# A change to a kernel

A Trainium2 kernel in Tile. Each change is traced through the code before it is run; then its result is given, and at the end why.

## The inputs

From the reference program:

~~~python
D_MODEL = 1024
BATCH = 1
SEQ = 256
DEPTH = 2
CTX_LEN = 256
GRID_W = 64
N_MIXERS = 2
N_HEADS = 8
HEAD_DIM = 64
V_DIM = 2 * HEAD_DIM
QK_WIDTH = N_HEADS * 2 * HEAD_DIM
V_WIDTH = N_HEADS * V_DIM
ROPE_THETA = 10000.0
ROPE_PAIRS = HEAD_DIM // 4
N_FOURIER_GROUPS = 4
FOURIER_GROUP = D_MODEL // N_FOURIER_GROUPS
D_FF = 2816
N_MOD = 9
Q_BLOCK = 128
EPS = 1e-6
N_ATTN_LAYERS = (DEPTH + N_MIXERS - 1) // N_MIXERS
N_FOURIER_LAYERS = DEPTH // N_MIXERS
kernel_name = "hybrid_diffattn_fnet_macaron_dit_block"
_drawn_inputs = setup_inputs
def setup_inputs(seed: int = 0) -> dict:
    key = jax.random.key(seed)
    ks = jax.random.split(key, 24)
    nrm = jax.random.normal
    f32 = jnp.float32
    NA, NF = N_ATTN_LAYERS, N_FOURIER_LAYERS
    return {
        "x": nrm(ks[0], (BATCH, SEQ, D_MODEL), f32),
        "c": nrm(ks[1], (BATCH, D_MODEL), f32),
        "ctx": nrm(ks[2], (BATCH, CTX_LEN, D_MODEL), f32),
        "c_ctx": nrm(ks[3], (D_MODEL,), f32),
        "norm_g": 1.0 + 0.05 * nrm(ks[4], (DEPTH, 3, D_MODEL), f32),
        "w_mod": 0.5 * nrm(ks[5], (DEPTH, D_MODEL, N_MOD * D_MODEL), f32) * D_MODEL ** -0.5,
        "b_mod": 0.01 * nrm(ks[6], (DEPTH, N_MOD * D_MODEL), f32),
        "ffn1_w_gu": nrm(ks[7], (DEPTH, D_MODEL, 2 * D_FF), f32) * D_MODEL ** -0.5,
        "ffn1_w_d": nrm(ks[8], (DEPTH, D_FF, D_MODEL), f32) * D_FF ** -0.5,
        "ffn2_w_gu": nrm(ks[9], (DEPTH, D_MODEL, 2 * D_FF), f32) * D_MODEL ** -0.5,
        "ffn2_w_d": nrm(ks[10], (DEPTH, D_FF, D_MODEL), f32) * D_FF ** -0.5,
        "attn_w_qkv": nrm(ks[11], (NA, D_MODEL, 2 * QK_WIDTH + V_WIDTH), f32) * D_MODEL ** -0.5,
        "attn_w_o": nrm(ks[12], (NA, V_WIDTH, D_MODEL), f32) * V_WIDTH ** -0.5,
        "attn_q_g": 1.0 + 0.05 * nrm(ks[13], (NA, HEAD_DIM), f32),
        "attn_k_g": 1.0 + 0.05 * nrm(ks[14], (NA, HEAD_DIM), f32),
        "attn_lam_q1": 0.1 * nrm(ks[15], (NA, HEAD_DIM), f32),
        "attn_lam_k1": 0.1 * nrm(ks[16], (NA, HEAD_DIM), f32),
        "attn_lam_q2": 0.1 * nrm(ks[17], (NA, HEAD_DIM), f32),
        "attn_lam_k2": 0.1 * nrm(ks[18], (NA, HEAD_DIM), f32),
        "attn_sub_g": 1.0 + 0.05 * nrm(ks[19], (NA, V_DIM), f32),
        "fourier_w": nrm(ks[20], (NF, D_MODEL, D_MODEL), f32) * D_MODEL ** -0.5,
    }
def setup_inputs(seed=0):
    import zlib
    import numpy as np
    out = dict(_drawn_inputs(seed))
    spreads = {}
    factors = {'norm_g': 2.694,
     'b_mod': 3.318,
     'attn_q_g': 8.0,
     'attn_k_g': 8.0,
     'attn_lam_q1': 6.559,
     'attn_lam_k1': 8.0,
     'attn_lam_q2': 6.974,
     'attn_lam_k2': 8.0,
     'attn_sub_g': 4.837}
    for name, (base, spread) in spreads.items():
        noise = np.random.default_rng([zlib.crc32(name.encode()), seed]).standard_normal(out[name].shape)
        drawn = base * np.exp(spread * noise) if base else spread * noise
        out[name] = __import__('jax').numpy.asarray(drawn.astype(out[name].dtype))
    for name, factor in factors.items():
        out[name] = (out[name] * factor).astype(out[name].dtype)
    return out
~~~

## The kernel

This version passes the check below.

~~~python
from contextlib import ExitStack, contextmanager, nullcontext
import concourse.bass as bass
import concourse.tile as tile
from concourse import mybir
from concourse.masks import make_identity
from concourse._compat import with_exitstack
F32 = mybir.dt.float32
F32R = mybir.dt.float32r
I32 = mybir.dt.int32
AF = mybir.ActivationFunctionType
ALU = mybir.AluOpType
AX = mybir.AxisListType
P = 128
D = 1024
KT = D // P
NT = 256
DFF = 2816
JT = DFF // P
JH = JT // 2
NH = 8
HD = 64
EPS = 1e-6
LAMBDA_INIT = 0.8 - 0.6 * 1.0
SLICES = ((0, 6), (6, 12), (12, 17), (17, 22))
ADA_SPLIT = 4
ROOM_GU0 = 5.6
ROOM_D0 = 2.2
ROOM1 = 0.75
AHEAD = 60
NFIRST = 3
ABUFS = 2
URGENT = 200
PE_ORDER = False
QPIECES = 2
MORE1 = dict(raw=1, whi=1, wlo=1)
MORE2 = dict(raw=1, whi=1, wlo=1)
TSIM = True
C_COND = 0
C_NG = C_COND + 2 * KT
C_BM = C_NG + 6 * KT
C_SG = C_BM + 2 * 72
C_END = C_SG + 1
R_QG, R_KG, R_LQ1, R_LK1, R_LQ2, R_LK2 = range(0, 6 * HD, HD)
T_COS = 0
T_SIN = T_COS + 2 * HD
T_FD = T_SIN + 2 * HD
NFD = 258
T_TD = T_FD + 2 * NFD
T_END = T_TD + 2 * 3 * NT
@with_exitstack
def tile_kernel(ctx: ExitStack, tc, xyT, small, rows, tables, w_mod0, w_mod, w_gu, w_d0, w_d, w_qkv, w_o, w_f, out):
    nc = tc.nc
    V, S, G, PE = nc.vector, nc.scalar, nc.gpsimd, nc.tensor
    const = ctx.enter_context(tc.tile_pool(name="const", bufs=1))
    raws = ctx.enter_context(tc.tile_pool(name="raws", bufs=3))
    whi = ctx.enter_context(tc.tile_pool(name="whi", bufs=2))
    wlo = ctx.enter_context(tc.tile_pool(name="wlo", bufs=2))
    work = ctx.enter_context(tc.tile_pool(name="work", bufs=2))
    tiny = ctx.enter_context(tc.tile_pool(name="tiny", bufs=4))
    psA = ctx.enter_context(tc.tile_pool(name="psA", bufs=2, space=bass.MemoryType.PSUM))
    psB = ctx.enter_context(tc.tile_pool(name="psB", bufs=2, space=bass.MemoryType.PSUM))
    psC = ctx.enter_context(tc.tile_pool(name="psC", bufs=2, space=bass.MemoryType.PSUM))
    def pB(name):
        return psB.tile([P, 512], F32, tag="psB", name=name)
    def pC(name):
        return psC.tile([P, 512], F32, tag="psC", name=name)
    def pA(name):
        return psA.tile([P, 2, 512], F32, tag="psA", name=name)
    def split(hi, lo, src):
        S.copy(hi, src)
        V.tensor_sub(lo, src, hi.bitcast(F32))
    class Ring:
        def __init__(self, pool, tag, dtype):
            self.base, self.tag, self.dtype = [pool] * pool_bufs[tag], tag, dtype
            self.extra, self.i = [], 0
        def tile(self, name):
            slots = self.base + self.extra
            pool = slots[self.i % len(slots)]
            self.i += 1
            return pool.tile([P, 2048], self.dtype, tag=self.tag, name=f"{self.tag}_{name}")
    pool_bufs = {"raw": 3, "whi": 2, "wlo": 2}
    rings = {"raw": Ring(raws, "raw", F32), "whi": Ring(whi, "whi", F32R), "wlo": Ring(wlo, "wlo", F32R)}
    @contextmanager
    def more_buffers(name, **counts):
        with ExitStack() as st:
            for tag, n in counts.items():
                pool = st.enter_context(tc.tile_pool(name=f"{name}_{tag}", bufs=n))
                rings[tag].extra = [pool] * n
            yield
            for tag in counts:
                rings[tag].extra = []
    def unit(ap, cols, name, pieces=1):
        with tc.high_priority(offset=AHEAD):
            raw = rings["raw"].tile(name)
            nc.sync.dma_start(raw[:, :cols], ap)
            hi, lo = rings["whi"].tile(name), rings["wlo"].tile(name)
            for i in range(pieces):
                c = slice(i * cols // pieces, (i + 1) * cols // pieces)
                split(hi[:, c], lo[:, c], raw[:, c])
        return hi, lo
    def mm3(ps, sh, sl, mh, ml, start, stop):
        PE.matmul(ps, sh, mh, start=start, stop=False)
        PE.matmul(ps, sh, ml, start=False, stop=False)
        PE.matmul(ps, sl, mh, start=False, stop=stop)
    def rsqrt(y, v, t):
        V.tensor_scalar(y.bitcast(I32), v.bitcast(I32), -0.5, 1597463007.0, op0=ALU.mult, op1=ALU.add)
        for _ in range(3):
            V.tensor_mul(t, y, y)
            V.scalar_tensor_tensor(t, t, -0.5, v, op0=ALU.mult, op1=ALU.mult)
            V.scalar_tensor_tensor(y, t, 1.5, y, op0=ALU.add, op1=ALU.mult)
    sm = const.tile([P, C_END], F32, name="sm")
    nc.sync.dma_start(sm, small)
    xy = const.tile([P, KT, 2 * NT], F32, name="xy")
    for i in range(4):
        S.dma_start(xy[:, 2 * i:2 * i + 2], xyT[:, 2 * i:2 * i + 2])
    ident = const.tile([P, P], F32, name="ident")
    make_identity(nc, ident)
    rw = const.tile([P, 2 * HD], F32, name="rw")
    G.dma_start(rw, rows[:, :2 * HD].partition_broadcast(P))
    ones = const.tile([P, P], F32, name="ones")
    V.memset(ones, 1.0)
    cs = const.tile([P, KT, 2], F32, name="cs")
    S.activation(cs, sm[:, C_COND:C_NG].rearrange("p (s k) -> p k s", s=2), AF.Silu)
    mod = const.tile([P, 2, 2, 9, KT], F32, name="mod")
    amul = const.tile([P, 2, 2, 3, KT], F32, name="amul")
    def first_products(dt, spool):
        raw = rings["raw"].tile(f"m0{dt}")
        nc.sync.dma_start(raw, w_mod0[dt])
        ps = pA(f"psr{dt}")[:, 0]
        for k in range(KT):
            PE.matmul(ps[:2, :256], cs[:, k, :], raw[:, k * 256:(k + 1) * 256], start=k == 0, stop=k == KT - 1)
        row = spool.tile([P, 256], F32, tag="row", name=f"mrow{dt}", bufs=4)
        S.copy(row[:2, :256], ps[:2, :256])
        return row
    def first_columns(dt, row):
        pt = pC(f"pst{dt}")
        for m in range(2):
            PE.matmul(pt[:, 2 * m:2 * m + 2], row[:2, m * P:(m + 1) * P], ident[:2, :2], start=True, stop=True)
        first_finish(dt, pt[:, 0:4].rearrange("p (m s) -> p m s", m=2))
    def first_finish(dt, col):
        for m in range(2):
            c = C_BM + m * KT + dt
            V.tensor_scalar_add(mod[:, 0, :, m, dt], col[:, m], sm[:, c:c + 1])
        c = C_NG + dt
        V.tensor_scalar(amul[:, 0, :, 0, dt], mod[:, 0, :, 1, dt], 1.0, sm[:, c:c + 1], op0=ALU.add, op1=ALU.mult)
    def products(w, c, out_col, pool):
        junk = pool.tile([P, D], F32, tag="junk", name="junk")
        V.scalar_tensor_tensor(junk, w, 1.0, c, op0=ALU.mult, op1=ALU.mult, accum_out=out_col)
    def conditions(pool, name):
        sb = pool.tile([P, 2, D], F32, name=name)
        nc.sync.dma_start(sb, rows[:, 6 * HD:].rearrange("o (s d) -> o s d", s=2).partition_broadcast(P))
        S.activation(sb, sb, AF.Silu)
        return sb
    def ada_steps(pool, sb, todo):
        sb = sb()
        for layer, m, streams in todo:
            col = tiny.tile([P, 2, KT], F32, tag="mcols", name=f"mcols_{layer}_{m}", bufs=2)
            for q in range(4):
                raw = rings["raw"].tile(f"m{layer}{m}{q}")
                nc.sync.dma_start(raw, w_mod[layer * 9 + m - 2, q])
                for i in range(2):
                    dt = 2 * q + i
                    for s in range(streams):
                        products(raw[:, i * D:(i + 1) * D], sb[:, s], col[:, s, dt:dt + 1], pool)
                if q == 3:
                    w = m // 3
                    b0 = C_BM + layer * 72 + m * KT
                    for s in range(streams):
                        V.tensor_add(mod[:, layer, s, m], col[:, s], sm[:, b0:b0 + KT])
                        if m % 3 == 1:
                            g0 = C_NG + (layer * 3 + w) * KT
                            V.scalar_tensor_tensor(amul[:, layer, s, w], mod[:, layer, s, m], 1.0, sm[:, g0:g0 + KT],
                                                   op0=ALU.add, op1=ALU.mult)
                        elif m % 3 == 2 and w != 1:
                            V.tensor_scalar_mul(mod[:, layer, s, m], mod[:, layer, s, m], 0.5)
                yield 2.3 * streams
    def sumsq(acc, dt, sl, eng=G):
        if dt == 0:
            S.activation(acc[:, sl], xy[:, dt, sl], AF.Square)
        else:
            sq = work.tile([P, 512], F32, tag="sq", name="sq")
            S.activation(sq[:, sl], xy[:, dt, sl], AF.Square)
            eng.tensor_add(acc[:, sl], acc[:, sl], sq[:, sl])
    def rstd_cols(acc, sl, name):
        nt = NT // P
        ps = pB(f"ss_{name}")
        for t in range(nt):
            PE.matmul(ps[:, t:t + 1], acc[:, sl.start + t * P:sl.start + (t + 1) * P], ones[:, 0:1],
                      start=True, stop=True)
        v = tiny.tile([P, nt], F32, tag="nv", name=f"nv_{name}", bufs=2)
        t_ = tiny.tile([P, nt], F32, tag="nt", name=f"nt_{name}", bufs=2)
        rc = tiny.tile([P, nt], F32, tag="rc", name=f"rc_{name}", bufs=2)
        V.tensor_scalar(v, ps[:, :nt], 1.0 / D, EPS, op0=ALU.mult, op1=ALU.add)
        rsqrt(rc, v, t_)
        return rc
    def finish_rstd(acc, sl, name):
        with tc.high_priority(offset=URGENT):
            return finish_rstd_(acc, sl, name)
    def finish_rstd_(acc, sl, name):
        rc = rstd_cols(acc, sl, name)
        ps = pB(f"rb_{name}")
        for t in range(NT // P):
            PE.matmul(ps[:, t * P:(t + 1) * P], rc[:, t:t + 1].to_broadcast([P, P]), ident, start=True, stop=True)
        r = work.tile([P, NT], F32, tag="rstd", name=f"rstd_{name}", bufs=2)
        S.copy(r, ps[:, :NT])
        return r
    def new_acc(name):
        return work.tile([P, 512], F32, tag="ssacc", name=f"ssacc_{name}", bufs=1)
    SX, SY = slice(0, NT), slice(NT, 2 * NT)
    xop_hi = const.tile([P, KT, 2 * NT], F32R, name="xop_hi")
    xop_lo = const.tile([P, KT, 2 * NT], F32R, name="xop_lo")
    def modulated(layer, w, s, r, dt):
        sl = (SX, SY)[s]
        h = work.tile([P, 512], F32, tag="hh", name="hmod")
        sh = mod[:, layer, s, 3 * w, dt:dt + 1]
        V.scalar_tensor_tensor(h[:, :NT], xy[:, dt, sl], amul[:, layer, s, w, dt:dt + 1], r, op0=ALU.mult, op1=ALU.mult)
        S.activation(xop_hi[:, dt, sl], h[:, :NT], AF.Identity, bias=sh)
        V.scalar_tensor_tensor(xop_lo[:, dt, sl], h[:, :NT], sh, xop_hi[:, dt, sl].bitcast(F32),
                               op0=ALU.add, op1=ALU.subtract)
    def scaled_shift(layer, w):
        sh = mod[:, layer, 0, 3 * w].unsqueeze(2).to_broadcast([P, KT, 2])
        split(xop_hi[:, :, NT:NT + 2], xop_lo[:, :, NT:NT + 2], sh)
    def scaled(layer, w, dt):
        a = amul[:, layer, 0, w, dt:dt + 1]
        S.activation(xop_hi[:, dt, :NT], xy[:, dt, :NT], AF.Copy, scale=a)
        V.scalar_tensor_tensor(xop_lo[:, dt, :NT], xy[:, dt, :NT], a, xop_hi[:, dt, :NT].bitcast(F32),
                               op0=ALU.mult, op1=ALU.subtract)
    def gate_up(layer, f, j, n, rstd, h_hi, h_lo, jj, fpool):
        nn = n if rstd is None else NT + 2
        hi, lo = unit(w_gu[layer, f, j], 2048, f"gu{layer}{f}{j}")
        ps = pA(f"gu_{layer}_{f}_{j}")
        for part in range(2):
            for k in range(KT):
                c = k * 256 + part * P
                mm3(ps[:, part, :nn], hi[:, c:c + P], lo[:, c:c + P], xop_hi[:, k, :nn], xop_lo[:, k, :nn],
                    k == 0, k == KT - 1)
        sg = work.tile([P, 512], F32, tag="sg", name="sg")
        h = work.tile([P, 512], F32, tag="hh", name="hh")
        if rstd is None:
            S.activation(sg[:, :n], ps[:, 0, :n], AF.Silu)
            V.tensor_mul(h[:, :n], sg[:, :n], ps[:, 1, :n])
        else:
            shw = tiny.tile([P, 2], F32, tag="shw", name="shw")
            S.copy(shw, ps[:, :, NT])
            gu = fpool.tile([P, 2, NT], F32, tag="gus", name="gus", bufs=2)
            V.tensor_mul(gu, ps[:, :, :NT], rstd.unsqueeze(1).to_broadcast([P, 2, NT]))
            S.activation(sg[:, :n], gu[:, 0, :], AF.Silu, bias=shw[:, 0:1])
            V.scalar_tensor_tensor(h[:, :n], gu[:, 1, :], shw[:, 1:2], sg[:, :n], op0=ALU.add, op1=ALU.mult)
        split(h_hi[:, jj, :], h_lo[:, jj, :], h[:, :n])
    def down(layer, f, dt, sl, hi, lo, c0, h_hi, h_lo, cnt):
        n = sl.stop - sl.start
        ps = (pB, pC)[dt % 2](f"dn_{layer}_{f}_{dt}_{sl.start}")
        for jj in range(cnt):
            c = c0 + jj * P
            mm3(ps[:, :n], hi[:, c:c + P], lo[:, c:c + P], h_hi[:, jj, sl], h_lo[:, jj, sl], jj == 0, jj == cnt - 1)
        for s in range(2):
            so = (SX, SY)[s]
            if sl.start <= so.start and so.stop <= sl.stop:
                V.scalar_tensor_tensor(xy[:, dt, so], ps[:, so.start - sl.start:so.stop - sl.start],
                                       mod[:, layer, s, 6 * f + 2, dt:dt + 1], xy[:, dt, so],
                                       op0=ALU.mult, op1=ALU.add)
    def ffn(layer, f, rstd, fpool, after, step):
        for half in range(2):
            h_hi = fpool.tile([P, JH, NT], F32R, tag="h_hi", name=f"h_hi_{layer}_{f}_{half}")
            h_lo = fpool.tile([P, JH, NT], F32R, tag="h_lo", name=f"h_lo_{layer}_{f}_{half}")
            for jj in range(JH):
                gate_up(layer, f, half * JH + jj, NT, rstd, h_hi, h_lo, jj, fpool)
                if half + jj > 1:
                    step(ROOM1)
            for dt in range(KT):
                hi, lo = unit(w_d[layer * 2 + f - 1, half, dt], JH * P, f"d{layer}{f}{half}{dt}")
                down(layer, f, dt, SX, hi, lo, 0, h_hi, h_lo, JH)
                if half == 1:
                    after(dt)
                step(ROOM1)
    class Steps:
        def __init__(self, gen):
            self.gen, self.due = gen, 0.0
        def __call__(self, room):
            self.due += room
            while self.due > 0:
                cost = next(self.gen, None)
                if cost is None:
                    return
                self.due -= cost
        def rest(self):
            for _ in self.gen:
                pass
    acc = new_acc("l0f0")
    with tc.tile_pool(name="start", bufs=1) as spool, more_buffers("x0", raw=2):
        xr = spool.tile([P, KT, 2 * NT], F32, name="xr")
        rows_ = {dt: first_products(dt, spool) for dt in range(NFIRST)}
        for i in range(KT):
            sumsq(acc, i, slice(0, 2 * NT), V)
        for s, sl in enumerate((SX, SY)):
            r0 = finish_rstd(acc, sl, f"l0f0{s}")
            V.tensor_mul(xr[:, :, sl], xy[:, :, sl], r0.unsqueeze(1).to_broadcast([P, KT, NT]))
        for dt in range(KT):
            if NFIRST <= dt + 2 < KT:
                rows_[dt + 2] = first_products(dt + 2, spool)
            first_columns(dt, rows_[dt])
            h = work.tile([P, 512], F32, tag="hh", name="hmod")
            for s, sl in enumerate((SX, SY)):
                V.tensor_scalar(h[:, sl], xr[:, dt, sl], amul[:, 0, s, 0, dt:dt + 1], mod[:, 0, s, 0, dt:dt + 1],
                                op0=ALU.mult, op1=ALU.add)
            split(xop_hi[:, dt], xop_lo[:, dt], h)
    acc = new_acc("l0a")
    with more_buffers("x1", **MORE1), tc.tile_pool(name="f00", bufs=1) as fpool, \
            tc.tile_pool(name="ada0", bufs=1) as apool:
        steps = Steps(ada_steps(apool, lambda: conditions(apool, "sb1"), [(0, m, 2) for m in (2, 3, 4)] + [(0, m, 1) for m in (5, 6, 7, 8)]
                                + [(1, m, 1) for m in range(0, ADA_SPLIT)]))
        for i, (a, b) in enumerate(SLICES):
            cnt = b - a
            h_hi = fpool.tile([P, 6, 2 * NT], F32R, tag="h_hi", name=f"h_hi_0{i}")
            h_lo = fpool.tile([P, 6, 2 * NT], F32R, tag="h_lo", name=f"h_lo_0{i}")
            for jj in range(cnt):
                gate_up(0, 0, a + jj, 2 * NT, None, h_hi, h_lo, jj, fpool)
                if a + jj > 0:
                    steps(ROOM_GU0)
            last = i == len(SLICES) - 1
            units = []
            for u in range(4):
                cols = 2 * cnt * P
                src = w_d0[u, 2 * P * a * P:2 * P * b * P].rearrange("(p c) -> p c", p=P)
                units.append(unit(src, cols, f"d0{i}{u}"))
                if last and u == 2:
                    continue
                for sl in ((SY, SX) if last and u == 3 else (slice(0, 2 * NT),)):
                    for uu in ((2, 3) if last and u == 3 else (u,)):
                        hi, lo = units[uu]
                        for d2 in range(2):
                            dt = 2 * uu + d2
                            down(0, 0, dt, sl, hi, lo, d2 * cnt * P, h_hi, h_lo, cnt)
                            if last:
                                sumsq(acc, dt, sl)
                    if last and u == 3:
                        r1 = finish_rstd(acc, sl, f"l0a{sl.start}")
                        for dt in range(KT):
                            modulated(0, 1, sl.start // NT, r1, dt)
                if not last:
                    steps(ROOM_D0)
        steps.rest()
    with tc.tile_pool(name="att", bufs=1) as ap1, tc.tile_pool(name="att2", bufs=2) as ap2:
        tb = work.tile([P, 512], F32, tag="sg", name="tb")
        G.dma_start(tb[:, :T_FD], tables[:, :T_FD])
        G.dma_start(tb[:, T_FD:], rows[:, 2 * HD:6 * HD].partition_broadcast(P))
        lt = tiny.tile([P, 2], F32, tag="lt", name="lt", bufs=2)
        for i, (a, b) in enumerate(((R_LQ1, R_LK1), (R_LQ2, R_LK2))):
            pr = work.tile([P, 512], F32, tag="hh", name="lam_pr")
            a, b = (T_FD - 2 * HD + c for c in (a, b))
            V.tensor_mul(pr[:, :HD], tb[:, a:a + HD], tb[:, b:b + HD])
            V.reduce_sum(lt[:, i:i + 1], pr[:, :HD], axis=AX.X)
        le = tiny.tile([P, 2], F32, tag="le", name="le", bufs=2)
        S.activation(le, lt, AF.Exp)
        nlam = tiny.tile([P, 1], F32, tag="lam", name="nlam", bufs=1)
        V.scalar_tensor_tensor(nlam, le[:, 1:2], -LAMBDA_INIT, le[:, 0:1], op0=ALU.add, op1=ALU.subtract)
        sgl = tiny.tile([P, 1], F32, tag="sgl", name="sgl", bufs=1)
        V.tensor_scalar_mul(sgl, sm[:, C_SG:C_SG + 1], 1.0 - LAMBDA_INIT)
        rt = ap1.tile([P, 2, 2, 2, HD], F32, name="rt")
        for i, gcol in enumerate((R_QG, R_KG)):
            gv = rw[:, gcol:gcol + HD]
            g4 = gv.rearrange("p (a b e) -> p a b e", a=2, b=2)
            for t in range(2):
                V.tensor_mul(rt[:, i, 0, t], tb[:, T_COS + t * HD:T_COS + (t + 1) * HD], gv)
                sn = tb[:, T_SIN + t * HD:T_SIN + (t + 1) * HD].rearrange("p (a b e) -> p a b e", a=2, b=2)
                o4 = rt[:, i, 1, t].rearrange("p (a b e) -> p a b e", a=2, b=2)
                for b in range(2):
                    V.tensor_mul(o4[:, :, b, :], sn[:, :, b, :], g4[:, :, 1 - b, :])
        def project(c, toks, evac):
            hi, lo = unit(w_qkv[c], 2048, f"qkv{c}", QPIECES)
            for b in range(len(toks) // 2):
                ps = pC(f"pj_{c}{b}").rearrange("p (t n) -> p t n", t=2)
                for i in range(2):
                    t = toks[2 * b + i]
                    tsl = slice(t * P, (t + 1) * P)
                    for k in range(KT):
                        wh, wl = hi[:, k * 256:(k + 1) * 256], lo[:, k * 256:(k + 1) * 256]
                        xh, xl = xop_hi[:, k, tsl], xop_lo[:, k, tsl]
                        PE.matmul(ps[:, i], xh, wh, start=k == 0, stop=False)
                        PE.matmul(ps[:, i], xh, wl, start=False, stop=False)
                        PE.matmul(ps[:, i], xl, wh, start=False, stop=k == KT - 1)
                    if i == 1:
                        evac(b, ps)
                    yield
        def head_scale(ps, mean, name):
            v = tiny.tile([P, 8], F32, tag="qv", name=f"qv{name}")
            r = tiny.tile([P, 8], F32, tag="qr", name=f"qr{name}")
            t_ = tiny.tile([P, 8], F32, tag="qt", name=f"qt{name}")
            sq = work.tile([P, 512], F32, tag="sq", name="qsq")
            S.activation(sq, ps.rearrange("p t n -> p (t n)"), AF.Square)
            V.reduce_sum(v, sq.rearrange("p (c e) -> p c e", e=HD), axis=AX.X)
            V.tensor_scalar(v, v, mean / HD, EPS * mean, op0=ALU.mult, op1=ALU.add)
            rsqrt(r, v, t_)
            return r
        def rotate(dst, ps, which):
            p4 = ps.rearrange("p t (c e) -> p t c e", e=HD)
            for t in range(2):
                V.tensor_mul(dst[:, t], p4[:, t], rt[:, which, 0, t].unsqueeze(1).to_broadcast([P, 4, HD]))
            m2 = work.tile([P, 512], F32, tag="sg", name="rot")
            for t in range(2):
                p5 = p4[:, t].rearrange("p c (a b e) -> p c a b e", a=2, b=2)
                o5 = m2[:, t * 256:(t + 1) * 256].rearrange("p (c a b e) -> p c a b e", c=4, a=2, b=2)
                sn = rt[:, which, 1, t].rearrange("p (a b e) -> p a b e", a=2, b=2)
                for b in range(2):
                    V.tensor_mul(o5[:, :, :, b, :], p5[:, :, :, 1 - b, :],
                                 sn[:, :, b, :].unsqueeze(1).to_broadcast([P, 4, 2, 16]))
            d = dst.rearrange("p t c e -> p (t c e)")
            ROTENG.tensor_add(d, d, m2)
        ROTENG = G
        KTOK = (2, 3, 0, 1)
        def projections(g):
            kr = ap2.tile([P, 4, 4, HD], F32, tag="kr", name=f"kr{g}")
            def k_evac(b, ps):
                r = head_scale(ps, 1.0, f"k{g}{b}")
                k3 = kr[:, 2 * b:2 * b + 2].rearrange("p t c e -> p (t c) e")
                if b == 0:
                    V.tensor_mul(k3, ps.rearrange("p t (c e) -> p (t c) e", e=HD),
                                 rw[:, R_KG:R_KG + HD].unsqueeze(1).to_broadcast([P, 8, HD]))
                else:
                    rotate(kr[:, 2:4], ps, 1)
                ROTENG.tensor_mul(k3, k3, r.unsqueeze(2).to_broadcast([P, 8, HD]))
            yield from project(4 + g, KTOK, k_evac)
            qr = ap2.tile([P, 2, 4, HD], F32, tag="qr", name=f"qr{g}")
            def q_evac(b, ps):
                r = head_scale(ps, float(HD), f"q{g}")
                rotate(qr, ps, 0)
                q3 = qr.rearrange("p t c e -> p (t c) e")
                ROTENG.tensor_mul(q3, q3, r.unsqueeze(2).to_broadcast([P, 8, HD]))
            yield from project(g, (0, 1), q_evac)
            v_hi = ap2.tile([P, 4, 256], F32R, tag="v_hi", name=f"v_hi{g}")
            v_lo = ap2.tile([P, 4, 256], F32R, tag="v_lo", name=f"v_lo{g}")
            yield from project(8 + g, KTOK, lambda b, ps: split(v_hi[:, 2 * b:2 * b + 2], v_lo[:, 2 * b:2 * b + 2], ps))
            todo[g] = kr, qr, v_hi, v_lo
        on_hi = ap1.tile([P, NH, NT], F32R, name="on_hi")
        on_lo = ap1.tile([P, NH, NT], F32R, name="on_lo")
        def attend(g, kr, qr, v_hi, v_lo):
            def transposed(src, ntok, h, nm):
                ps = pB(f"{nm}T{g}{h}")
                for t in range(ntok):
                    PE.transpose(ps[:, t * P:(t + 1) * P], src[:, t, 2 * h:2 * h + 2].rearrange("p c e -> p (c e)"),
                                 ident)
                hi = ap2.tile([P, ntok * P], F32R, tag=f"{nm}_hi", name=f"{nm}_hi{g}{h}")
                lo = ap2.tile([P, ntok * P], F32R, tag=f"{nm}_lo", name=f"{nm}_lo{g}{h}")
                split(hi, lo, ps[:, :ntok * P])
                return hi, lo
            s0 = tiny.tile([P, 2, 2], F32, tag="s0", name=f"s0{g}", bufs=2)
            def scores(h, qt):
                k_hi, k_lo, q_hi, q_lo = kq[h]
                sl = slice(qt * P, (qt + 1) * P)
                ps = pA(f"s{g}{h}{qt}")
                for c in range(2):
                    cp = slice(c * HD, (c + 1) * HD)
                    mm3(ps[:, c], q_hi[cp, sl], q_lo[cp, sl], k_hi[cp, :], k_lo[cp, :], True, True)
                mx = tiny.tile([P, 2], F32, tag="mx", name="mx")
                V.reduce_max(mx, ps, axis=AX.X, negate=True)
                p = ap2.tile([P, 2, 512], F32, tag="p", name="p", bufs=2)
                s1 = tiny.tile([P, 1], F32, tag="s1", name="s1")
                sums = (s0[:, h, qt:qt + 1], s1)
                for c in (1, 0):
                    S.activation(p[:, c], ps[:, c], AF.Exp, bias=mx[:, c:c + 1], accum_out=sums[c])
                r1_ = tiny.tile([P, 1], F32, tag="r1", name="r1", bufs=2)
                V.reciprocal(r1_, s1)
                V.tensor_scalar(r1_, r1_, sums[0], nlam, op0=ALU.mult, op1=ALU.mult)
                V.scalar_tensor_tensor(p[:, 0], p[:, 1], r1_, p[:, 0], op0=ALU.mult, op1=ALU.add)
                return p
            def weights_t(h, qt, p, a):
                sl = slice(qt * P, (qt + 1) * P)
                ps = pB(f"aT{g}{h}{qt}")
                for kt in range(4):
                    PE.transpose(ps[:, kt * P:(kt + 1) * P], p[:, 0, kt * P:(kt + 1) * P], ident)
                split(a[0][:, :, sl], a[1][:, :, sl], ps.rearrange("p (k q) -> p k q", q=P))
            def new_a():
                return [ap2.tile([P, 4, NT], F32R, tag=t, name=t, bufs=ABUFS) for t in ("a_hi", "a_lo")]
            def values(h, a, pso):
                es = slice(h * P, (h + 1) * P)
                for kt in range(4):
                    mm3(pso[:, h * NT:(h + 1) * NT], v_hi[:, kt, es], v_lo[:, kt, es], a[0][:, kt, :], a[1][:, kt, :],
                        kt == 0, kt == 3)
            kq = []
            for h in range(2):
                kq.append((*transposed(kr, 4, h, "k"), *transposed(qr, 2, h, "q")))
                yield
            p00 = scores(0, 0)
            yield
            p01 = scores(0, 1)
            yield
            a = new_a()
            weights_t(0, 0, p00, a)
            p10 = scores(1, 0)
            yield
            weights_t(0, 1, p01, a)
            p11 = scores(1, 1)
            yield
            pso = pB(f"o{g}")
            b = new_a()
            weights_t(1, 0, p10, b)
            values(0, a, pso)
            yield
            weights_t(1, 1, p11, b)
            yield
            values(1, b, pso)
            yield
            oT = work.tile([P, 512], F32, tag="hh", name="oT")
            sq = work.tile([P, 512], F32, tag="sq", name="osq")
            S.activation(sq, pso, AF.Square)
            S.copy(oT, pso)
            psn = pB(f"on{g}")
            for i in range(4):
                PE.matmul(psn[:, i:i + 1], sq[:, i * P:(i + 1) * P], ones[:, 0:1], start=True, stop=True)
            s0f = s0.rearrange("p h t -> p (h t)")
            ov = tiny.tile([P, 4], F32, tag="ov", name="ov", bufs=2)
            ot = tiny.tile([P, 4], F32, tag="ot", name="ot", bufs=2)
            orr = tiny.tile([P, 4], F32, tag="orr", name="orr", bufs=2)
            V.scalar_tensor_tensor(ov, s0f, EPS, s0f, op0=ALU.mult, op1=ALU.mult)
            V.scalar_tensor_tensor(ov, psn[:, :4], 1.0 / P, ov, op0=ALU.mult, op1=ALU.add)
            rsqrt(orr, ov, ot)
            yield
            psr = pB(f"or{g}")
            for i in range(4):
                PE.matmul(psr[:, i * P:(i + 1) * P], orr[:, i:i + 1].to_broadcast([P, P]), ident, start=True, stop=True)
            V.scalar_tensor_tensor(oT, oT, sgl, psr, op0=ALU.mult, op1=ALU.mult)
            o3 = oT.rearrange("p (h n) -> p h n", h=2)
            split(on_hi[:, 2 * g:2 * g + 2], on_lo[:, 2 * g:2 * g + 2], o3)
        def wo(c0, h0, nh, each):
            starts = list(range(c0, c0 + KT * nh * P, 2048))
            units = []
            for dt in range(KT):
                ps = (pC if nh == 6 else (pB, pC)[dt % 2])(f"wo{c0}{dt}")
                for h in range(nh):
                    blk = dt * nh + h
                    while len(units) <= min(blk // 16 + 1, len(starts) - 1):
                        c = starts[len(units)]
                        units.append(unit(w_o[:, c:c + 2048], 2048, f"wo{c}", QPIECES))
                    hi, lo = units[blk // 16]
                    c = blk % 16 * P
                    mm3(ps[:, :NT], hi[:, c:c + P], lo[:, c:c + P], on_hi[:, h0 + h], on_lo[:, h0 + h],
                        h == 0, h == nh - 1)
                V.scalar_tensor_tensor(xy[:, dt, :NT], ps[:, :NT], mod[:, 0, 0, 5, dt:dt + 1], xy[:, dt, :NT],
                                       op0=ALU.mult, op1=ALU.add)
                each(dt)
                yield
        acc = new_acc("l0f1")
        def last(dt):
            scaled(0, 2, dt)
            sumsq(acc, dt, SX)
        todo = [None] * 4
        def together(*gens):
            gens = list(gens)
            while gens:
                for it in list(gens):
                    if next(it, gens) is gens:
                        gens.remove(it)
        together(projections(0))
        with tc.manual_schedule(engines={mybir.EngineType.PE}) if PE_ORDER else nullcontext():
            for g in range(4):
                together(attend(g, *todo[g]), projections(g + 1) if g < 3 else wo(0, 0, 6, lambda dt: None))
        scaled_shift(0, 2)
        together(wo(KT * 6 * P, 6, 2, last))
    def run_ffn(layer, f, acc, fpool, nxt, step):
        r = finish_rstd(acc, SX, f"l{layer}f{f}")
        acc2 = new_acc(f"after{layer}{f}")
        def after(dt):
            if dt == 0 and nxt[1] != 1:
                scaled_shift(*nxt)
            scaled(*nxt, dt)
            sumsq(acc2, dt, SX)
        ffn(layer, f, r, fpool, after, step)
        return acc2
    with more_buffers("x2", **MORE2), tc.tile_pool(name="f01", bufs=1) as fpool, \
            tc.tile_pool(name="ada1", bufs=1) as apool:
        steps = Steps(ada_steps(apool, lambda: conditions(apool, "sb2"), [(1, m, 1) for m in range(ADA_SPLIT, 9)]))
        acc = run_ffn(0, 1, acc, fpool, (1, 0), steps)
        acc = run_ffn(1, 0, acc, fpool, (1, 1), steps)
        steps.rest()
    with tc.tile_pool(name="fou", bufs=1) as fp:
        fd_hi = fp.tile([P, 2, NFD], F32R, name="fd_hi")
        fd_lo = fp.tile([P, 2, NFD], F32R, name="fd_lo")
        tf = fp.tile([P, T_END - T_FD], F32, name="tf")
        nc.sync.dma_start(tf, tables[:, T_FD:])
        split(fd_hi, fd_lo, tf[:, :T_TD - T_FD].rearrange("p (a b) -> p a b", a=2))
        td_hi = fp.tile([P, 2, 3, NT], F32R, name="td_hi")
        td_lo = fp.tile([P, 2, 3, NT], F32R, name="td_lo")
        split(td_hi, td_lo, tf[:, T_TD - T_FD:].rearrange("p (a b c) -> p a b c", a=2, b=3))
        f_hi = fp.tile([P, 4, 2, NT], F32R, name="f_hi")
        f_lo = fp.tile([P, 4, 2, NT], F32R, name="f_lo")
        cols = ((1, NFD // 2 + 1, 2), (0, NFD // 2, 1))
        sf_hi = fp.tile([P, 2, 4], F32R, name="sf_hi")
        sf_lo = fp.tile([P, 2, 4], F32R, name="sf_lo")
        split(sf_hi, sf_lo, mod[:, 1, 0, 3].rearrange("p (g k) -> p k g", k=2))
        psc = pB("fshift")
        for i, (c0, _, _) in enumerate(cols):
            for kk in range(2):
                mm3(psc[:, 4 * i:4 * i + 4], fd_hi[:, kk, c0:c0 + P], fd_lo[:, kk, c0:c0 + P],
                    sf_hi[:, kk], sf_lo[:, kk], kk == 0, kk == 1)
        fsh = tiny.tile([P, 2, 4], F32, tag="fsh", name="fsh", bufs=1)
        V.tensor_scalar_mul(fsh, psc[:, :8].rearrange("p (i g) -> p i g", i=2), 16.0)
        rc = rstd_cols(acc, SX, "l1m")
        for g in range(4):
            z_hi = fp.tile([P, 2, NFD], F32R, tag="z_hi", name="z_hi", bufs=2)
            z_lo = fp.tile([P, 2, NFD], F32R, tag="z_lo", name="z_lo", bufs=2)
            for t in range(2):
                ps = pB(f"z{g}{t}")
                tsl = slice(t * P, (t + 1) * P)
                for kk in range(2):
                    mm3(ps[:, :NFD], xop_hi[:, 2 * g + kk, tsl], xop_lo[:, 2 * g + kk, tsl],
                        fd_hi[:, kk], fd_lo[:, kk], kk == 0, kk == 1)
                S.activation(z_hi[:, t], ps[:, :NFD], AF.Copy, scale=rc[:, t:t + 1])
                V.scalar_tensor_tensor(z_lo[:, t], ps[:, :NFD], rc[:, t:t + 1], z_hi[:, t].bitcast(F32),
                                       op0=ALU.mult, op1=ALU.subtract)
            ps = pA(f"f{g}")
            for i, (c0, s0_, sg_) in enumerate(cols):
                for t in range(2):
                    mm3(ps[:, i, :NT], z_hi[:, t, c0:c0 + P], z_lo[:, t, c0:c0 + P],
                        td_hi[:, t, 0], td_lo[:, t, 0], t == 0, False)
                for t in range(2):
                    mm3(ps[:, i, :NT], z_hi[:, t, s0_:s0_ + P], z_lo[:, t, s0_:s0_ + P],
                        td_hi[:, t, sg_], td_lo[:, t, sg_], False, t == 1)
            V.tensor_add(ps[:, :, 0], ps[:, :, 0], fsh[:, :, g])
            split(f_hi[:, g], f_lo[:, g], ps[:, :, :NT])
        acc = new_acc("l1f1")
        scaled_shift(1, 2)
        for u in range(4):
            hi, lo = unit(w_f[u], 2048, f"wf{u}")
            for d2 in range(2):
                dt = u * 2 + d2
                ps = pB(f"wf{dt}")
                for k in range(8):
                    c = k * 256 + d2 * P
                    mm3(ps[:, :NT], hi[:, c:c + P], lo[:, c:c + P], f_hi[:, k // 2, k % 2], f_lo[:, k // 2, k % 2],
                        k == 0, k == 7)
                V.scalar_tensor_tensor(xy[:, dt, :NT], ps[:, :NT], mod[:, 1, 0, 5, dt:dt + 1], xy[:, dt, :NT],
                                       op0=ALU.mult, op1=ALU.add)
                scaled(1, 2, dt)
                sumsq(acc, dt, SX)
    with more_buffers("x4", **MORE2), tc.tile_pool(name="f11", bufs=1) as fpool:
        r = finish_rstd(acc, SX, "l1f1")
        ffn(1, 1, r, fpool, lambda dt: nc.sync.dma_start(out[:, dt, :], xy[:, dt, :NT]), lambda room: None)
def _tables():
    import numpy as np
    f32 = np.float32
    pairs = HD // 4
    row = np.repeat(np.arange(NT // 64, dtype=f32), 64)
    col = np.tile(np.arange(64, dtype=f32), NT // 64)
    inv = f32(10000.0) ** (-(np.arange(pairs, dtype=f32) / f32(pairs)))
    inv = inv.astype(f32)
    ang = np.stack([row[:, None] * inv, col[:, None] * inv], axis=1).astype(f32)
    cos, sin = np.cos(ang), np.sin(ang)
    cosx = np.stack([cos, cos], axis=2).reshape(NT, HD)
    sinx = np.stack([-sin, sin], axis=2).reshape(NT, HD)
    n = np.arange(NT)
    ang = 2.0 * np.pi * (np.outer(n, n) % NT) / NT
    c, s = np.cos(ang) / 16.0, np.sin(ang) / 16.0
    order = [128] + list(range(1, 128)) + [0]
    zero = np.zeros((NT, 1))
    fd = np.concatenate([c[:, order], zero, s[:, 1:128], zero], axis=1)
    td = np.stack([c, s, -s], axis=1)
    def part(a):
        return a.reshape(2, P, -1).transpose(1, 0, 2).reshape(P, -1)
    return np.concatenate([part(cosx), part(sinx), part(fd), part(td)], axis=1).astype(f32)
def kernel(x, c, ctx, c_ctx, norm_g, w_mod, b_mod, ffn1_w_gu, ffn1_w_d, ffn2_w_gu, ffn2_w_d, attn_w_qkv, attn_w_o,
           attn_q_g, attn_k_g, attn_lam_q1, attn_lam_k1, attn_lam_q2, attn_lam_k2, attn_sub_g, fourier_w):
    import numpy as np
    import concourse.bacc as bacc
    from concourse.bass_utils import run_bass_kernel_spmd
    A = np.asarray
    cat, con = np.concatenate, np.ascontiguousarray
    def ptile(a):
        a = A(a).reshape(-1, KT, P)
        return a.transpose(2, 0, 1).reshape(P, -1)
    xy = cat([A(x)[0], A(ctx)[0]], axis=0).T.reshape(KT, P, 2 * NT).transpose(1, 0, 2)
    small = cat([ptile(A(c)[0]), ptile(c_ctx), ptile(norm_g), A(b_mod).reshape(2, 72, P).transpose(2, 0, 1).reshape(P, -1),
                 A(attn_sub_g)[0].reshape(P, 1)], axis=1)
    rows = cat([A(v)[0] for v in (attn_q_g, attn_k_g, attn_lam_q1, attn_lam_k1, attn_lam_q2, attn_lam_k2)]
               + [A(c)[0], A(c_ctx)])[None]
    wm = A(w_mod).reshape(2, KT, P, 9, KT, P)
    wm0 = wm[0, :, :, :2].transpose(3, 1, 0, 2, 4).reshape(KT, P, 2048)
    wmr = wm.transpose(0, 3, 4, 5, 1, 2).reshape(18, 4, 2, P, D)[2:].transpose(0, 1, 3, 2, 4).reshape(16, 4, P, 2048)
    gu = np.stack([A(ffn1_w_gu), A(ffn2_w_gu)], axis=1)
    gu = gu.reshape(2, 2, KT, P, 2, JT, P).transpose(0, 1, 5, 3, 2, 4, 6).reshape(2, 2, JT, P, 2048)
    wd = np.stack([A(ffn1_w_d), A(ffn2_w_d)], axis=1)
    wd0 = wd[0, 0].reshape(JT, P, 4, 2, P)
    wd0 = cat([wd0[a:b].transpose(2, 1, 3, 0, 4).reshape(4, -1) for a, b in SLICES], axis=1)
    wd = wd.reshape(4, 2, JH, P, KT, P)[1:].transpose(0, 1, 4, 3, 2, 5).reshape(3, 2, KT, P, JH * P)
    wq = A(attn_w_qkv)[0].reshape(KT, P, 12, 256).transpose(2, 1, 0, 3).reshape(12, P, 2048)
    wo = A(attn_w_o)[0].reshape(NH, P, KT, P)
    wo = cat([wo[:6].transpose(1, 2, 0, 3).reshape(P, -1), wo[6:].transpose(1, 2, 0, 3).reshape(P, -1)], axis=1)
    order = []
    for g in range(4):
        order += [g * 256 + i for i in [*range(1, 128), 0]]
        order += [g * 256 + i for i in [128, *range(255, 128, -1)]]
    wf = A(fourier_w)[0][order].reshape(KT, P, 4, 256).transpose(2, 1, 0, 3).reshape(4, P, 2048)
    ins = {"xyT": xy, "small": small, "rows": rows, "tables": _tables(), "w_mod0": wm0, "w_mod": wmr, "w_gu": gu,
           "w_d0": wd0, "w_d": wd,
           "w_qkv": wq, "w_o": wo, "w_f": wf}
    nc = bacc.Bacc("TRN2", target_bir_lowering=False, num_devices=1)
    arrays, args = {}, []
    for name, a in ins.items():
        a = con(a)
        arrays[f"in_{name}"] = a
        args.append(nc.dram_tensor(f"in_{name}", a.shape, mybir.dt.from_np(a.dtype), kind="ExternalInput").ap())
    args.append(nc.dram_tensor("out_t", (P, KT, NT), F32, kind="ExternalOutput").ap())
    with tile.TileContext(nc, schedule_with_timeline_sim=TSIM) as tc:
        tile_kernel(tc, *args)
    r = run_bass_kernel_spmd(nc, [arrays], core_ids=[0])
    o = r.results[0]["out_t"]
    return con(o.transpose(2, 1, 0).reshape(1, NT, D))
~~~

## The check

Each version is built for the chip and then run in the instruction-level simulator with its race detector on. The run must end, and the outputs must be finite and agree with the reference within bounds. A version can fail by a data race, a semaphore race, a deadlock, NaN or inf, wrong values, a read of memory that it has not written, or a refusal by the build. The simulator fills memory that was never written with NaN and refuses most reads of bytes that still belong to an earlier tile. Tile gives a tile its slot at its first write; tiles of one tag take their slots in the order in which the code first writes them, while other ready work may be reordered; a deadlock over slots is found when the kernel is built.

## Change 1, to the kernel above

~~~diff
--- before.py
+++ after.py
@@ -29,6 +29,13 @@
 AHEAD = 60
 NFIRST = 3
 ABUFS = 2
+TPOOL = "psB"
+BLANK = 2
+BASE = (0, 1, 2, 3, 5, 6, 8, 9, 10, 11, 13)
+LAST = (0, 1, 2, 3, 4, 5, 6, 7, 8, 10, 12)
+OFF = (2, 12, 22, 32)
+FILL = "k0 q0 v0 k1 q1 v1 k2 q2 v2 k3 q3 v3 - - w"
+PRE = 6
 URGENT = 200
 PE_ORDER = False
 QPIECES = 2
@@ -405,11 +412,12 @@
                     V.tensor_mul(o5[:, :, :, b, :], p5[:, :, :, 1 - b, :],
                                  sn[:, :, b, :].unsqueeze(1).to_broadcast([P, 4, 2, 16]))
             d = dst.rearrange("p t c e -> p (t c e)")
-            ROTENG.tensor_add(d, d, m2)
-        ROTENG = G
+            G.tensor_add(d, d, m2)
         KTOK = (2, 3, 0, 1)
-        def projections(g):
+        krs, qrs, vals = [None] * 4, [None] * 4, [None] * 4
+        def project_k(g):
             kr = ap2.tile([P, 4, 4, HD], F32, tag="kr", name=f"kr{g}")
+            krs[g] = kr
             def k_evac(b, ps):
                 r = head_scale(ps, 1.0, f"k{g}{b}")
                 k3 = kr[:, 2 * b:2 * b + 2].rearrange("p t c e -> p (t c) e")
@@ -418,24 +426,28 @@
                                  rw[:, R_KG:R_KG + HD].unsqueeze(1).to_broadcast([P, 8, HD]))
                 else:
                     rotate(kr[:, 2:4], ps, 1)
-                ROTENG.tensor_mul(k3, k3, r.unsqueeze(2).to_broadcast([P, 8, HD]))
+                G.tensor_mul(k3, k3, r.unsqueeze(2).to_broadcast([P, 8, HD]))
             yield from project(4 + g, KTOK, k_evac)
+        def project_q(g):
             qr = ap2.tile([P, 2, 4, HD], F32, tag="qr", name=f"qr{g}")
+            qrs[g] = qr
             def q_evac(b, ps):
                 r = head_scale(ps, float(HD), f"q{g}")
                 rotate(qr, ps, 0)
                 q3 = qr.rearrange("p t c e -> p (t c) e")
-                ROTENG.tensor_mul(q3, q3, r.unsqueeze(2).to_broadcast([P, 8, HD]))
+                G.tensor_mul(q3, q3, r.unsqueeze(2).to_broadcast([P, 8, HD]))
             yield from project(g, (0, 1), q_evac)
+        def project_v(g):
             v_hi = ap2.tile([P, 4, 256], F32R, tag="v_hi", name=f"v_hi{g}")
             v_lo = ap2.tile([P, 4, 256], F32R, tag="v_lo", name=f"v_lo{g}")
+            vals[g] = v_hi, v_lo
             yield from project(8 + g, KTOK, lambda b, ps: split(v_hi[:, 2 * b:2 * b + 2], v_lo[:, 2 * b:2 * b + 2], ps))
-            todo[g] = kr, qr, v_hi, v_lo
         on_hi = ap1.tile([P, NH, NT], F32R, name="on_hi")
         on_lo = ap1.tile([P, NH, NT], F32R, name="on_lo")
-        def attend(g, kr, qr, v_hi, v_lo):
+        def attend(g):
+            kr, qr = krs[g], qrs[g]
             def transposed(src, ntok, h, nm):
-                ps = pB(f"{nm}T{g}{h}")
+                ps = (pB if TPOOL == "psB" else pC)(f"{nm}T{g}{h}")
                 for t in range(ntok):
                     PE.transpose(ps[:, t * P:(t + 1) * P], src[:, t, 2 * h:2 * h + 2].rearrange("p c e -> p (c e)"),
                                  ident)
@@ -472,6 +484,7 @@
             def new_a():
                 return [ap2.tile([P, 4, NT], F32R, tag=t, name=t, bufs=ABUFS) for t in ("a_hi", "a_lo")]
             def values(h, a, pso):
+                v_hi, v_lo = vals[g]
                 es = slice(h * P, (h + 1) * P)
                 for kt in range(4):
                     mm3(pso[:, h * NT:(h + 1) * NT], v_hi[:, kt, es], v_lo[:, kt, es], a[0][:, kt, :], a[1][:, kt, :],
@@ -491,11 +504,11 @@
             weights_t(0, 1, p01, a)
             p11 = scores(1, 1)
             yield
-            pso = pB(f"o{g}")
             b = new_a()
             weights_t(1, 0, p10, b)
+            yield
+            pso = pB(f"o{g}")
             values(0, a, pso)
-            yield
             weights_t(1, 1, p11, b)
             yield
             values(1, b, pso)
@@ -543,19 +556,29 @@
         def last(dt):
             scaled(0, 2, dt)
             sumsq(acc, dt, SX)
-        todo = [None] * 4
-        def together(*gens):
-            gens = list(gens)
-            while gens:
-                for it in list(gens):
-                    if next(it, gens) is gens:
-                        gens.remove(it)
-        together(projections(0))
-        with tc.manual_schedule(engines={mybir.EngineType.PE}) if PE_ORDER else nullcontext():
+        def fill():
+            for what in FILL.split():
+                if what == "-":
+                    yield
+                elif what == "w":
+                    yield from wo(0, 0, 6, lambda dt: None)
+                else:
+                    yield from {"k": project_k, "q": project_q, "v": project_v}[what[0]](int(what[1]))
+        filler = fill()
+        tasks = [None] * 4
+        for slot in range(-PRE, 60):
             for g in range(4):
-                together(attend(g, *todo[g]), projections(g + 1) if g < 3 else wo(0, 0, 6, lambda dt: None))
+                when = LAST if g == 3 else BASE
+                for _ in range(when.count(slot - OFF[g])):
+                    if tasks[g] is None:
+                        tasks[g] = attend(g)
+                    next(tasks[g], None)
+            next(filler, None)
+        for _ in filler:
+            pass
         scaled_shift(0, 2)
-        together(wo(KT * 6 * P, 6, 2, last))
+        for _ in wo(KT * 6 * P, 6, 2, last):
+            pass
     def run_ffn(layer, f, acc, fpool, nxt, step):
         r = finish_rstd(acc, SX, f"l{layer}f{f}")
         acc2 = new_acc(f"after{layer}{f}")
~~~

### Trace

1. The diff, hunk by hunk.
- Constants: `TPOOL`, `BLANK` (unused), `BASE`, `LAST`, `OFF`, `FILL`, `PRE`.
- `rotate`: `ROTENG` becomes `G`, same engine; lists `krs`, `qrs`, `vals`; `project_k` split off (tag `kr`, `ap2`, 2 slots).
- `project_q`, `project_v` become separate generators (tags `qr`, `v_hi`, `v_lo`, 2 slots each); `attend(g)` fetches `krs[g]`, `qrs[g]`; `transposed` stays on `pB`.
- `values` fetches `vals[g]` when called.
- In `attend`, `pso = pB(f"o{g}")` moves behind a yield; `values(0)` and `weights_t(1, 1)` share a step (tag `psB`, 2 slots).
- `together` gives way to a slot loop over `fill()` and four `attend` generators; the last `wo` runs in a plain loop.

2. Filler timetable. `project` yields once per token tile: k 4, q 2, v 4, so 10 per group. The filler advances once per slot from -6, after the tasks. Group g: k at 10g-6..10g-3, q at 10g-2 and 10g-1, v at 10g..10g+3. So v3 ends at 33, the dashes take 34 and 35, and `wo` dt 0..7 takes 36..43.

3. Steps of `attend`. n1, n2: transposes of h 0, 1. n3: `scores(0,0)`. n4: `scores(0,1)`. n5: `weights_t(0,0)`, p10. n6: `weights_t(0,1)`, p11. n7: `weights_t(1,0)`. n8: `pso`, `values(0)`, `weights_t(1,1)`. n9: `values(1)`. n10: `oT`, `sq`, `psn`, `rsqrt`. n11: `psr`, split into `on_hi`/`on_lo`. That is 11 calls, and both `BASE` and `LAST` have 11 entries, so each generator completes.
Slots for g=0: 2,3,4,5,7,8,10,11,12,13,15; g=1 adds 10, g=2 adds 20. For g=3: 32..40, then 42, 44.

4. Are `kr`, `qr`, `v` written before they are read? `attend(g)` starts at 10g+2, after q ends at 10g-1. `values` first runs at 10g+11 (g=3: 39), after v ends at 10g+3. `krs[g]` is captured at the start and never reassigned. No list entry is None when used.

5. Is `on_hi` written before `wo` reads it? `wo(0, 0, 6, ...)` reads `on_hi[:, h0 + h]` for heads 0..5 from slot 36. `attend(2)` n11 writes heads 4 and 5 at 22+13 = 35. The two dashes hold `wo` back until exactly the next slot. Heads 6 and 7 are written at 44, and the final `wo` follows the loop.

6. SBUF tags of `ap2`. `kr{g+2}` is first written at about 10g+15, and `kr{g}` is last read at 10g+3. `v{g+2}` is written from 10g+21, and `v{g}` is last read at 10g+12. `k_hi`/`q_hi`: h 0 is last read at n4, h 1 at n6 (10g+8), and the next group writes at 10g+12. For `p`: p10 takes p00's slot after `weights_t(0,0)` in n5, p11 follows `weights_t(0,1)` in n6, p10 is read at n7, p11 at n8 (10g+11), and the next p00 comes at 10g+14. For `a_hi`/`a_lo`: `b` is last read at 10g+12, and the next `a` is written at 10g+17. Every reuse comes after the old tile's last reader in code order.

7. `psB`, two slots, across the overlap of g=0 and g=1. First writes in order:
- slot 10: `aT010`, split at once;
- slot 11: `o0` (live until n10 at slot 13), then `aT011`, split at once;
- slot 12: g=0 `values(1)` into `o0`; then g=1 n1: `kT10`, `qT10`;
- slot 13: g=0 n10 reads `pso` through `S.activation(sq, pso, AF.Square)` and `S.copy(oT, pso)`, then `on0`; then g=1 `kT11`, `qT11`;
- slot 15: `or0`, read in the same step.
At slot 12 `o0` holds one slot while two short tiles pass. Can `qT10` need `o0`'s slot? The scheduler allocates from a free pool: `kT10` takes the slot freed by `aT011`, and `qT10` takes it after `split(hi, lo, ps[:, :ntok * P])` of `kT10`. That split needs `k_hi` and `k_lo` slots, free since slot 8. At most two tiles are live in code order.

8. If slots went strictly in turn instead, `kT10` would wait for `o0`'s release at slot 13. That release needs `values(1)` (issued before `kT10`), an `sq` slot, an `hh` slot and the two ScalarE reads. None of these depends on `kT10` by data; only a `psB` write order could tie them, and `on0` is not needed for the release. The scheduler may reorder ready work, so no cycle forms. Tag `sq`: `osq` at 13 follows k1's `qsq` (slots 5, 7) and q1's at 9, all read at once.

9. Long-lived work tiles. `oT` (tag `hh`, 2 slots) is live from 13 to 15. No other `hh` tile is made in the loop: `scaled` allocates none, and the `each` of the first `wo` is empty. `rot` (tag `sg`) is consumed inside `rotate`. `s0` (2 slots): `s0{g}` is read up to n10 at 10g+13, `s0{g+1}` is first written at 10g+14. `orr` is live 13 to 15, and its next tile comes 10 slots later. The `tiny` tag `qr` is a different pool from the `ap2` tag `qr`.

10. `psC`. A `pj` tile is open across two slots and evacuated on the second. Only the filler uses `pC` in the loop, since `TPOOL == "psB"`, and `wo` with `nh == 6` closes each tile within its step. Both halves `ps[:, i]` share a bank, but the group for i=0 ends before i=1's `start`. The Trainium skill, PSUM — Partial Sum Buffer, says a first matmul clears the written-bits and leaves the data, so the finished half survives.

11. `pso` accumulation. `values(0)` completes its group at n8; `values(1)` starts at n9 in other columns of the bank, again after the first is closed. The transposes between them go to another live tile and so another bank. Both readers of `pso` are on ScalarE.

12. Weight rings. `whi` has 2 slots. `wo` with nh=6 loads units 0 and 1 at dt 0; v3's unit was last read at 33. Unit 2 is requested at blk 16 (dt 2, h 4), after unit 0's last use at blk 15. The `while` line closes it.

13. Tail for g=3. `o3` at 39, `aT311`, `values(1)` at 40, reads at 42, `or3` at 44, with no other group on `psB`. `scaled_shift(0, 2)` overwrites `xop_hi[:, :, NT:NT + 2]` after v3's reads in code order, and Tile tracks that dependency. `xy` updates keep their order.

14. Space and operands. Tags, shapes, `bufs` and engines are unchanged, so nothing grows; in the changed lines GpSimd touches only SBUF tiles `d`, `k3`, `q3`, `m2`, `r`.

15. Weighing. Every read follows its writer in code order, and no tag has more live tiles than slots. The riskiest new access is `wo`'s read of `on_hi` heads 4 and 5 at slot 36, closed by the two dashes in `FILL` against n11 at slot 35. Next is `o{g}` holding a `psB` slot across the next group's transposes, closed in steps 7 and 8. The version is expected to pass, with a slot deadlock at build as the residual risk.

Verdict before the run: it passes the check (chance of passing: 88 in 100).

### Result

The version passed the check.

## Why change 1 passed

A near version read memory that it had not written, or went out of bounds:

~~~text
RuntimeError: Attempt to read data for sbuf tensor on_hi_3054 (id: 435) accessed memory that's potentially conflicting with
  - raw_gu0019_2457 (line 83, id: 365)
~~~

From that version to this one (the hunks that bear on the fault; 3 others are left out):

~~~diff
--- before.py
+++ after.py
@@ -31,6 +31,10 @@
 ABUFS = 2
 TPOOL = "psB"
-SLOTS = (2, 3, 4, 5, 7, 8, 10, 11, 12, 13, 15)
-SLOTS3 = (2, 3, 4, 5, 6, 7, 8, 9, 10, 12, 14)
+BLANK = 2
+BASE = (0, 1, 2, 3, 5, 6, 8, 9, 10, 11, 13)
+LAST = (0, 1, 2, 3, 4, 5, 6, 7, 8, 10, 12)
+OFF = (2, 12, 22, 32)
+FILL = "k0 q0 v0 k1 q1 v1 k2 q2 v2 k3 q3 v3 - - w"
+PRE = 6
 URGENT = 200
 PE_ORDER = False
@@ -554,20 +558,17 @@
             sumsq(acc, dt, SX)
         def fill():
-            yield from project_k(0)
-            yield from project_q(0)
-            for g in range(4):
-                yield from project_v(g)
-                if g < 3:
-                    yield from project_k(g + 1)
-                    yield from project_q(g + 1)
-            yield from wo(0, 0, 6, lambda dt: None)
+            for what in FILL.split():
+                if what == "-":
+                    yield
+                elif what == "w":
+                    yield from wo(0, 0, 6, lambda dt: None)
+                else:
+                    yield from {"k": project_k, "q": project_q, "v": project_v}[what[0]](int(what[1]))
         filler = fill()
         tasks = [None] * 4
-        for _ in range(6):
-            next(filler)
-        for slot in range(50):
+        for slot in range(-PRE, 60):
             for g in range(4):
-                when = SLOTS3 if g == 3 else SLOTS
-                for _ in range(when.count(slot - 10 * g)):
+                when = LAST if g == 3 else BASE
+                for _ in range(when.count(slot - OFF[g])):
                     if tasks[g] is None:
                         tasks[g] = attend(g)
~~~

The tightest place is the first `wo(0, 0, 6, lambda dt: None)`, whose matmuls read `on_hi[:, h0 + h]` and `on_lo` for heads 0 to 5. Heads 4 and 5 are written only by the closing `split(on_hi[:, 2 * g:2 * g + 2], ...)` of `attend(2)`, at slot 22 + 13 = 35. The rule comes from the code: a read depends only on writes traced before it, so slot order decides.

`v3` fills slots 30 to 33, the two dashes in `FILL` take 34 and 35, and `wo` starts at 36.

The near version has the same `attend` timetable (`SLOTS` ends at 20 + 15 = 35 for g = 2), but its `fill()` goes from `project_v(3)` straight into `wo`, so dt 0 runs at slot 34 and reads heads 4 and 5 before any write. The message fits: it names `on_hi_3054` against `raw_gu0019_2457`, likely a tile of the closed extra `raw` pool whose bytes `att` reused. On a chip those stale bytes would likely enter `xy[:, 0, :NT]` (not run).

The original kernel was safe because `together` paired `wo` with `attend(3)`, after `attend(2)` had ended. Tasks run before `next(filler, None)`, so one dash would already give the right order (not run).

The trace in hindsight. Step 5 decided it: write at slot 35, first read at 36.

Two numbers fail for g = 2, where group 3 follows `LAST`. Step 6, "the next `a` is written at 10g+17": it is 32 + 4 = 36, not 37, still after the last read of `b` at 32. Step 9, "its next tile comes 10 slots later": `orr` is written at 33, then 42, 9 slots later. Neither changes the finding.

Steps 7 and 8 rested on how the scheduler hands out `psB` slots, and step 8's "no cycle forms" was partly a guess. The build succeeded, which settles that doubt over a slot deadlock.

To carry over. When generators are interleaved by a slot timetable, compute for each shared tile the slot of its last producing step and of the first consuming step, counting padding yields and the order inside one slot.
